# A change to a kernel

A Trainium2 kernel in raw Bass. Each change is traced through the code before it is run; then its result is given, and at the end why.

## The inputs

From the reference program:

~~~python
D_MODEL = 1024
BATCH = 1
SEQ = 512
DEPTH = 1
N_MEM = 256
A_HEADS = 8
HEAD_DIM = 64
A_WIDTH = A_HEADS * HEAD_DIM
IDX_HEADS = 4
IDX_DIM = 64
TOPK_MAX = 256
Q_BLOCK = 128
B_GROUPS = 8
B_WIDTH = D_MODEL - A_WIDTH
CONV_B_WIDTH = 31
MIX_WIDTH = A_WIDTH + B_WIDTH
ROPE_THETA = 500000.0
ROT_DIM = HEAD_DIM // 4
CROSS_HEADS = 4
CROSS_HEAD_DIM = D_MODEL // CROSS_HEADS
D_FF = 2816
FFN_CONV_WIDTH = 3
EPS = 1e-6
IN_SPLITS = (A_WIDTH, HEAD_DIM, HEAD_DIM, IDX_HEADS * IDX_DIM, IDX_DIM, IDX_HEADS, 2 * B_WIDTH)
IN_COLS = sum(IN_SPLITS)
DEPTH_2 = 2
SSM_GROUP = 16
N_GROUPS = D_MODEL // SSM_GROUP
SSM_STATE = 64
N_HEADS = 16
HEAD_DIM_2 = D_MODEL // N_HEADS
ATTN_DIM = N_HEADS * HEAD_DIM_2
D_FF_2 = 4 * D_MODEL
N_A_LAYERS = DEPTH_2 // 2
N_B_LAYERS = DEPTH_2 - N_A_LAYERS
RMS_EPS = 1e-6
DT_MIN = 1e-3
DT_MAX = 1e-1
_drawn_inputs = setup_inputs
def setup_inputs(seed=0):
    out = dict(first_inputs(seed))
    for name, value in second_inputs(seed + 1).items():
        if name != "x":
            out[name + "_2"] = value
    return out
def setup_inputs(seed=0):
    import zlib
    import numpy as np
    out = dict(_drawn_inputs(seed))
    spreads = {}
    factors = {'norm_mix_g': 3.052,
     'conv_b_b': 2.751,
     'ln_b_g': 4.911,
     'ln_b_b': 5.279,
     'norm_cross_g': 8.0,
     'norm_mem_g': 8.0,
     'norm_ffn_g': 3.635,
     'ffn_conv_b': 5.258,
     'ssm_a_re_2': 8.0,
     'ssm_b_re_2': 3.432,
     'ssm_b_im_2': 3.433,
     'ssm_c_re_2': 3.363,
     'ssm_c_im_2': 3.439}
    for name, (base, spread) in spreads.items():
        noise = np.random.default_rng([zlib.crc32(name.encode()), seed]).standard_normal(out[name].shape)
        drawn = base * np.exp(spread * noise) if base else spread * noise
        out[name] = __import__('jax').numpy.asarray(drawn.astype(out[name].dtype))
    for name, factor in factors.items():
        out[name] = (out[name] * factor).astype(out[name].dtype)
    return out
~~~

## The kernel

This version passes the check below. Parts that the changes do not touch are left out, as marked.

~~~python
from contextlib import ExitStack
import numpy as np
import concourse.bass as bass
from concourse import mybir
F32 = mybir.dt.float32
F32R = mybir.dt.float32r
I32 = mybir.dt.int32
ALU = mybir.AluOpType
ACT = mybir.ActivationFunctionType
AX = mybir.AxisListType.X
P = 128
T = 512
TB = T // P
D = 1024
KC = D // P
# ... lines 16 to 33 left out
LAG = 4
# ... lines 35 to 46 left out
START = {}
NUNITS = 0
for _name, _c in ORDER:
    START[_name] = NUNITS
# ... lines 51 to 69 left out
STAGED = {"sparse": 0, "cross": 4, "fox": 8}
HALVES = {"sparse": 1, "cross": 9, "fox": 17}
# ... lines 72 to 90 left out
def build_program(nc, A, out):
    ctx = ExitStack()
    with ctx:
        first = (nc.sbuf_base + 127) // 128 * 128
        def at(name, shape, dt, offset):
            return nc.alloc_sbuf_tensor_at(name, shape, dt, offset=first + offset)
# ... lines 97 to 101 left out
        PH = at("PH", [P, KC, T], F32R, 16384)
        PL = at("PL", [P, KC, T], F32R, 32768)
# ... lines 104 to 123 left out
        CST = at("CST", [P, NCST], F32, 194560)
# ... lines 125 to 164 left out
        JP = 32
        BB = at("BB", [P, 2, JP, 16], F32, 139264)
        CC = at("CC", [P, 2, JP, 16], F32, 143360)
        PW = at("PW", [P, 2, LAG + 1, JP], F32, 147456)
        UT = at("UT", [P, 2, JP], F32, 149760)
        RHO = at("RHO", [P, JP], F32, 150016)
        LAM = at("LAM", [P, 3, JP], F32, 150144)
        SW = at("SW", [P, 10, JP], F32, 150528)
        S5ROW = at("S5ROW", [JP, 3, P], F32, 151808)
# ... lines 174 to 182 stand in the diff
        SPV = at("SPV", [P, 2, 4, NM], F32, 32768)
        VR = at("VR", [P, 2, 4, NM], F32, 36864)
        WR = at("WR", [P, 2, 4, NM], F32, 40960)
        GC = at("GC", [P, 2, LAG + 1, 4, 16], F32, 45056)
        CL = at("CL", [P, 2, 2, LAG + 1, 4, 2, 16], F32, 155648)
        GT = at("GT", [P, 2, LAG, 4, 16], F32, 165888)
# ... lines 189 to 216 left out
        IDENT, ROTM, TRI, ONES = (CST[:, i * P:(i + 1) * P] for i in range(4))
# ... lines 218 to 226 left out
        FOUR = ctx.enter_context(nc.psum_tensor("FOUR", [P, 4, 512], F32))
        S = [FOUR[:, 0, :], FOUR[:, 1, :]]
        TR = [FOUR[:, 2, :], FOUR[:, 3, :]]
        O = bank("O")
# ... lines 231 to 235 left out
        unit_done = sem("unit_done")
# ... lines 237 to 267 left out
        row_in, c_in, b_in, row_t, row_out, c_t, c_out = (
            sem(n) for n in ("s5_row_in", "s5_c_in", "s5_b_in", "s5_row_t", "s5_row_out", "s5_c_t", "s5_c_out"))
        angle_ready, sin_cos, den_inv, params = (
            sem(n) for n in ("angle_ready", "sin_cos", "den_inv", "s5_params"))
# ... lines 272 to 289 left out
        pv_done = sem("pv_done")
        cvs_in, k_lo = sem("cvs_in"), sem("k_lo")
        staged = sem("staged")
        o_hi, o_lo = sem("o_hi"), sem("o_lo")
        def weights(name):
            return A[name].rearrange("l (c p) n -> (l c) p n", p=P).rearrange("c p n -> p c n")
# ... lines 296 to 300 left out
        w_kvf = A["w_kvf_2"].rearrange("(c p) n -> p c n", p=P)
        w_up2 = [A["mlp_w1_2"][l].rearrange("(c p) n -> p c n", p=P) for l in range(2)]
        w_down2 = [A["mlp_w2_2"][l].rearrange("(c p) n -> p c n", p=P) for l in range(2)]
# ... lines 304 to 311 left out
        def keys(kind, t):
            return NMEM if kind == "cross" else (t % TB + 1) * P
        SLOTS = {"sparse": 4, "cross": 2, "fox": 4}
        AHEAD = {"sparse": 3, "cross": 2, "fox": 3}
        SIZE = {"sparse": 8, "cross": 4, "fox": 8}
        OUT = {"sparse": (QH, QL), "cross": (QH, QL), "fox": (PH, PL)}
        def unit_at(name, i, s, g=0):
            return START[name] + 2 * i + s
        block = ctx.enter_context(nc.Block())
        @block.sync
        def _(sp):
            def load(u, s, src):
                if not isinstance(u, int) or u >= 2:
                    sp.wait_ge(w_lo, u - 1)
                sp.dma_start(RAW[:, s, 0:src.shape[1], :], src).then_inc(w_landed[s], 16)
            sp.dma_start(CST[:], A["constants"]).then_inc(cst_in, 16)
            sp.dma_start(XROW[:], A["x"][0].rearrange("(b p) d -> p b d", p=P)).then_inc(x_in, 16)
            sp.dma_start(MROW[:], A["mem"][0].rearrange("(b p) d -> p b d", p=P)).then_inc(mem_in, 16)
            for s in range(2):
                load(s, s, w_in[:, :, (GA, GG)[s]:(GA, GG)[s] + P])
            with sp.Fori(1, 4) as i:
                for s in range(2):
                    load(unit_at("glu", i, s), s, w_in[:, :, bass.ds(i * P + (GA, GG)[s], P)])
# ... lines 335 to 341 stand in the diff
                    sp.wait_ge(branch_lo, BCH)
# ... lines 343 to 355 stand in the diff
                        load(unit_at(f"ffn{g}", i, s), s, w[:, :, bass.ds(i * P + g * P, P)])
                with sp.Fori(0, 4) as i:
                    for s in range(2):
                        load(unit_at(f"down{g}", i, s), s, w_down[:, g:g + n, bass.ds(i * 2 * P + s * P, P)])
            def loads(name, n, w, rows=slice(0, KC), first=0):
                with sp.Fori(0, n // 2) as i:
                    for s in range(2):
                        load(unit_at(name, i, s), s, w[:, rows, bass.ds(i * 2 * P + (s * P + first), P)])
# ... lines 364 to 367 left out
            with sp.Fori(0, 8) as i:
                for s in range(2):
                    load(unit_at("s5glu", i, s), s, w_glu[:, :, bass.ds(i * P + s * D, P)])
            mlp(0)
            sp.wait_ge(fw_zero, 1)
            for j in range(4):
                sp.dma_start(FWR[:, :, 32 * j:32 * j + NHEAD], w_kvf[:, :, 2 * D:2 * D + NHEAD]).then_inc(fw_in, 16)
                sp.dma_start(BF[32 * j:32 * j + NHEAD, :], A["b_f_2"].rearrange("(h o) -> h o", o=1)).then_inc(fw_in, 16)
# ... lines 376 to 379 left out
            for c in range(KC):
                sp.wait_ge((y_even, y_odd)[c % 2], c // 2 + 1)
                sp.dma_start(out[0].rearrange("(b p) d -> p b d", p=P)[:, :, c * P:(c + 1) * P],
                             YROW[:, :, c * P:(c + 1) * P]).then_inc(stored, 16)
            sp.wait_ge(stored, 16 * KC)
        @block.scalar
        def _(act):
            def round_weights(u, s):
                act.wait_ge(w_landed[s], (u - s) * 8 + 16)
                if not isinstance(u, int) or u >= 2:
                    act.wait_ge(unit_done, u - 1)
# ... lines 391 to 405 left out
            act.dma_start(POSI[:], A["positions"].to_broadcast([P, T])).then_inc(pos_in, 16)
            for name, rows, t in VECTORS:
                r = COLUMN[name][1]
                flat = A[name] if len(A[name].shape) == 1 else A[name].rearrange(
                    "a b -> (a b)") if len(A[name].shape) == 2 else A[name].rearrange("a b c -> (a b c)")
                act.dma_start(VROW[r:r + rows, t, :], flat.rearrange("(r p) -> r p", p=P)).then_inc(vec_in, 16)
            act.wait_ge(cst_in, 16)
            act.activation(IDR[:], IDENT, ACT.Copy).then_inc(cst_r, 1)
# ... lines 414 to 453 left out
            for half in range(2):
                act.activation(VSH[0][:, :, half, half * 64:half * 64 + 64],
                               S[0][:, 0:TB * 64].rearrange("p (b f) -> p b f", b=TB), ACT.Copy).then_inc(v_hi, 1)
# ... lines 457 to 459 left out
            for n in range(3 * IDXH):
# ... lines 461 to 464 left out
                act.activation(E[:, n % 2, 0:nk], S[n % 2][:, 0:nk], ACT.Relu).then_inc(index_relu, 1)
            for name, to in (("memk", KM), ("memv", VM)):
                with act.Fori(0, 4) as i:
                    for s in range(2):
                        u = unit_at(name, i, s)
                        round_weights(u + 1, 1 - s)
                        act.wait_ge(unit_done, u + 1)
# ... lines 472 to 479 left out
            def turned_high(kind, c, t):
                n, qb, kb = TILES[kind] + SIZE[kind] * c + t, t % TB, keys(kind, t) // P
                act.wait_ge(t_ready, n + 5)
                if qb == 0:
                    act.wait_ge(pv_done, HALVES[kind] + 2 * c + t // TB)
# ... lines 485 to 504 left out
            def attend(kind, n_groups):
                size, ahead = SIZE[kind], 2
                def group(c, b, first, last):
                    n = TILES[kind] + size * c
                    for t in range(size):
                        if not last or t + ahead < size:
                            exponentials(kind, n + t + ahead, t + ahead)
                        turned_high(kind, c, t)
                        if t == 0 and not first:
                            out_high(kind, c - 1)
                        if t == 1 and kind == "cross" and not last:
                            heads_high(c + 1, 1 - b)
                        if t == size - 2 and not last:
                            values_high(kind, c + 1, 1 - b)
                if kind == "cross":
                    heads_high(0, 0)
                values_high(kind, 0, 0)
                for t in range(ahead):
                    exponentials(kind, TILES[kind] + t, t)
                groups(act, n_groups, group)
                out_high(kind, n_groups - 1)
            def high_out(bank_, to, k):
                act.wait_ge(pv_done, k)
# ... lines 528 to 531 left out
            for j in range(2):
                act.wait_ge(diag_used, 4 * j + 4)
                act.activation(CV[2 + j][:], (ST, O)[j][:], ACT.Identity, bias=column("conv_b_b", 2 + j))\
                   .then_inc(conv_pe, 1)
            act.sem_inc(e_done, 4)
            attend("sparse", 4)
# ... lines 538 to 548 left out
            def residual(name, norm, gain, hi, i, g=None):
                for s in range(2):
                    u = START[name] + 2 * i + s
                    c = 2 * i + s
                    round_weights(u + 1, 1 - s)
                    prepare(norm, c, gain, hi[:, bass.ds(c, 1), :], s, (unit_out, u + 1))
            residual("out", "cross", "norm_cross_g", PH, 0)
            with act.Fori(1, 4) as i:
                residual("out", "cross", "norm_cross_g", PH, i)
            def plain(name, i, norm=None):
                for s in range(2):
                    round_weights(unit_at(name, i, s) + 1, 1 - s)
                    if s == 0 and norm:
                        standard_deviation(norm)
# ... lines 563 to 574 stand in the diff
                    for s in range(2):
                        round_weights(unit_at(f"ffn{g}", i, s) + 1, 1 - s)
                        if s == 0 and isinstance(i, int):
                            standard_deviation("ffn")
                    act.wait_ge(gate_conv, g + i + 1)
                    act.activation(H1[:], H1[:], ACT.Silu).then_inc(gate_act, 1)
                    hidden(hid_ready, i, H2[:], g + i + 1)
                if g == 0:
                    ffn(0)
                with act.Fori(g == 0, n) as i:
                    ffn(i)
# ... lines 586 to 597 left out
            def mixer_input(c, b):
# ... lines 599 to 601 left out
                act.activation(UC[:, b, :].rearrange("p (i m) -> p m i", i=LAG),
                               UN[:, b, :].rearrange("p (m i) -> p m i", i=LAG), ACT.Copy)\
                   .then_inc(uc_ready, 1)
            def mixer(c, b, more):
# ... lines 606 to 608 left out
                for j in range(4):
                    rows = slice(32 * j, 32 * j + 32)
                    act.activation(KB[rows, b, :, 32 * j:32 * j + 32],
                                   O[rows, 0:32 * LAG].rearrange("p (k c) -> p k c", k=LAG), ACT.Copy).then_inc(kb_in, 1)
# ... lines 613 to 639 left out
            with act.Fori(0, 4) as i:
                for b in range(2):
# ... lines 642 to 644 left out
                    act.wait_ge(unit_done, unit_at("s5glu", c, 1) + 1)
# ... lines 646 to 682 left out
            def kv(i, b):
# ... lines 684 to 688 left out
                if b == 0 and isinstance(i, int):
                    act.wait_ge(unit_done, START["kv"])
# ... lines 691 to 703 left out
            act.wait_ge(unit_done, START["wo"])
# ... lines 705 to 720 left out
        def _(pool):
            def remainder(u, s):
                pool.wait_ge(w_hi, u + 1)
                pool.tensor_tensor(WL[:, s], RAW[:, s], WH[:, s], ALU.subtract).then_inc(w_lo, 1)
# ... lines 725 to 742 left out
            for j in range(8):
                remainder(START["in"] + j + 1, (j + 1) % 2)
                if j in (2, 3):
                    pool.wait_ge(u_hi, j - 1)
                    pool.tensor_tensor(UL[:, j - 2, :], U[:, j, :], UH[:, j - 2, :], ALU.subtract).then_inc(u_lo, 1)
# ... lines 748 to 750 left out
            def diagonals(j):
# ... lines 752 to 755 left out
                for to, w in ((DGH, WCH), (DGL, WCL)):
                    taps = w[:].rearrange("p (k c) -> p k c", c=BCH)[:, first:first + n, c]
                    ins = pool.tensor_tensor(to[j % 2][:, 0:n, :], IDENT[:, None, :].to_broadcast([P, n, P]),
                                             taps.bitcast(F32)[:, :, None].to_broadcast([P, n, P]), ALU.mult)
                ins.then_inc(diag_ready, 1)
            for j in range(8):
                rows = P if j not in (0, 3) else 64
                pool.wait_ge(rot_done, j + 1)
                pool.tensor_tensor(DS[0:rows, j, :], DS[0:rows, j, :], COS[0:rows, :], ALU.mult).then_inc(rope_cos, 1)
            pool.wait_ge(v_hi, 3)
            pool.tensor_tensor(KSL[0][:], KD[:, 1, :], KSH[0][:], ALU.subtract).then_inc(k_lo, 1)
# ... lines 767 to 782 left out
            def queries(c, b, first, last):
# ... lines 784 to 786 left out
                pool.tensor_tensor(AQL[b][:], DS[:, bass.ds(c + 4, 1), :], AQH[b][:], ALU.subtract).then_inc(staged, 1)
# ... lines 788 to 790 left out
            for c in range(BCH):
                pool.wait_ge(branch_hi, c + 1)
                pool.tensor_tensor(QL[:, 4 + c, :], CV[c][:], QH[:, 4 + c, :], ALU.subtract).then_inc(branch_lo, 1)
            def residual(name, norm, i, last=False):
                for s in range(2):
                    if not last or s == 0:
                        remainder(START[name] + 2 * i + s + 1, 1 - s)
                    add_square(norm, 2 * i + s, s)
            residual("out", "cross", 0)
            with pool.Fori(1, 4) as i:
                residual("out", "cross", i)
# ... lines 802 to 805 left out
            pool.tensor_copy(S5ROW[:, 2, :].rearrange("j (g p) -> j g p", g=2),
                             DTROW[:, :, None].to_broadcast([JP, 2, 64])).then_inc(row_out, 1)
            def heads_low(c, b, first, last):
                pool.wait_ge(q_hi, 2 * c + 1)
                pool.tensor_tensor(CQL[b][:], QT[:, bass.ds(2 * c, 2), :], CQH[b][:], ALU.subtract)
                pool.wait_ge(q_hi, 2 * c + 2)
                pool.tensor_tensor(CKL[b][:], KM[:, bass.ds(2 * c, 2), :], CKH[b][:], ALU.subtract).then_inc(staged, 1)
# ... lines 813 to 870 stand in the diff
            pool.memset(G[:, 0:2], 0.0).then_inc(g_zero, 1)
            for g, n in FFN_GROUPS:
                with pool.Fori(0, n) as i:
                    for s in range(2):
                        remainder(unit_at(f"ffn{g}", i, s) + 1, 1 - s)
                if g != FFN_GROUPS[-1][0]:
                    with pool.Fori(0, 4) as i:
                        for s in range(2):
                            remainder(unit_at(f"down{g}", i, s) + 1, 1 - s)
# ... lines 880 to 885 stand in the diff
            pool.nop().then_inc(zeroed, 1)
            for c in range(KC):
                add_square("s5", c, c % 2)
            def generate(c, b):
                four = bass.ds(4 * c, 4)
                if not isinstance(c, int) or c >= 2:
                    pool.wait_ge(k_mm, c - 1)
                for ri in range(2):
                    for j in range(2):
                        a = PW[:, j if ri == 0 else 1 - j, 0:LAG, four][:, :, :, None].to_broadcast([P, LAG, 4, 16])
                        d = BB[:, j, four, :][:, None, :, :].to_broadcast([P, LAG, 4, 16])
                        pool.tensor_tensor(GT[:, j], a, d, ALU.mult)
                    pool.drain()
                    for g in range(2):
                        rows = slice(64 * g, 64 * g + 64)
                        pool.tensor_tensor(W1T[b][rows, :, ri, :, g, :], GT[rows, 0], GT[rows, 1],
                                           (ALU.subtract, ALU.add)[ri])
                    pool.drain()
                pool.nop().then_inc(gen_ready, 1)
            def generate_c(c, b):
# ... lines 906 to 908 left out
                for ri in range(2):
                    for j in range(2):
                        a = PW[:, j if ri == 0 else 1 - j, :, four][:, :, :, None].to_broadcast([P, LAG + 1, 4, 16])
                        d = CC[:, j, four, :][:, None, :, :].to_broadcast([P, LAG + 1, 4, 16])
                        pool.tensor_tensor(GC[:, j], a, d, ALU.mult)
                    pool.drain()
                    for g in range(2):
                        rows = slice(64 * g, 64 * g + 64)
                        pool.tensor_tensor(CL[rows, b, ri, :, :, g, :], GC[rows, ri], GC[rows, 1 - ri],
                                          (ALU.add, ALU.subtract)[ri])
                    pool.drain()
                pool.nop().then_inc(cl_ready, 1)
# ... lines 921 to 958 left out
            pool.tensor_tensor(FWL[:], FWR[:], FWH[:], ALU.subtract).then_inc(fw_lo, 1)
# ... lines 960 to 965 left out
            def heads(c, b, first, last):
# ... lines 967 to 972 left out
                for half in range(2):
# ... lines 974 to 976 left out
                    pool.drain().then_inc(staged, 1)
                    if half == 0:
                        pool.wait_ge(v_t, 5 + c)
                        pool.tensor_copy(VS[:], VT[:, bass.ds(c, 1), :]).then_inc(cvs_in, 1)
# ... lines 981 to 991 left out
        def _(pe):
            def unit(u, s, xh, xl, n=T, kc=KC, chunks=None):
# ... lines 994 to 1004 left out
                mm.then_inc(unit_done, 1)
# ... lines 1006 to 1045 left out
            for j in range(8):
                rows = P if j not in (0, 3) else 64
                pe.wait_ge(unit_out, START["in"] + j + 1)
# ... lines 1049 to 1061 left out
            for n in range(3 * IDXH):
                qb, h = n // IDXH + 1, n % IDXH
                rows = slice(h % 2 * 64, h % 2 * 64 + 64)
                if n >= 2:
                    pe.wait_ge(index_relu, n - 1)
                pe.matmul(S[n % 2][:, 0:(qb + 1) * P], DS[rows, 1 + h // 2, qb * P:(qb + 1) * P],
                          KD[rows, 0, 0:(qb + 1) * P], start=True, stop=True).then_inc(index_mm, 1)
# ... lines 1069 to 1077 left out
            def scores(kind, c, b, t):
# ... lines 1079 to 1082 left out
                if kind == "fox" and t % TB == 0:
                    pe.wait_ge(staged, STAGED[kind] + 2 * c + t // TB + 1)
                elif t == 0:
                    pe.wait_ge(staged, STAGED[kind] + c + 1)
# ... lines 1087 to 1090 left out
                else:
                    rows = slice(half * 64, half * 64 + 64)
# ... lines 1093 to 1108 left out
            def values(kind, c, b, half):
                pe.wait_ge(pt_lo, TILES[kind] + SIZE[kind] * c + 4 * half + 6)
                if kind == "cross":
                    pe.wait_ge(v_lo, c + 3)
                    pe.wait_ge(o_lo, PAIRS["cross"] + 2 * c)
                    for m in range(2):
# ... lines 1115 to 1117 left out
                        mm.then_inc(pv_done, 1)
# ... lines 1119 to 1127 left out
                mm.then_inc(pv_done, 1)
            def turn_values(kind, c, first):
                if kind == "cross":
                    pe.wait_ge(cvs_in, c + 1)
# ... lines 1132 to 1138 left out
                if kind == "fox":
                    pe.wait_ge(cvs_in, c + 5)
# ... lines 1141 to 1145 left out
            def attend(kind, n_groups):
                size, ahead = SIZE[kind], AHEAD[kind]
                halves = size // TB
                def group(c, b, first, last):
                    for t in range(size):
                        if t + ahead < size:
                            scores(kind, c, b, t + ahead)
                        elif not last:
                            scores(kind, c + 1, 1 - b, t + ahead - size)
                        turn(kind, c, t)
                        if t == 0 and not first:
                            values(kind, c - 1, 1 - b, halves - 1)
                        if t == TB:
                            values(kind, c, b, 0)
                        if t == size // 2 and not last:
                            turn_values(kind, c + 1, False)
                turn_values(kind, 0, True)
                for t in range(ahead):
                    scores(kind, 0, 0, t)
                groups(pe, n_groups, group)
                values(kind, n_groups - 1, 1, halves - 1)
            pe.wait_ge(u_lo, 2)
            for j in range(8):
                c, first = j // 4, j % 4 * TAPS
                n = min(TAPS, CONVW - first)
                out_ = (ST, O)[c][:]
# ... lines 1172 to 1178 left out
            pe.sem_inc(pv_done, 1)
            pe.wait_ge(sel_ready, TB)
            pe.wait_ge(k_lo, 1)
            attend("sparse", 4)
            pe.wait_ge(conv_done, 2)
            pe.wait_ge(conv_pe, 2)
            for c in range(BCH):
                mm = pe.matmul(S[0][:], ONES, CV[c][:], start=(c == 0), stop=(c == BCH - 1))
# ... lines 1187 to 1194 left out
            def normed(name, norm, xh, xl, pairs):
                unit(START[name], 0, xh, xl, chunks=(op_lo, NOPERAND[norm]))
                column_sums(norm)
                unit(START[name] + 1, 1, xh, xl)
                spread_scales(norm)
                with pe.Fori(1, pairs) as i:
# ... lines 1201 to 1209 stand in the diff
                ri, first = j // 2, j % 2 * 4
                if j >= 2:
                    pe.wait_ge(c_out, j - 1)
                for k in range(4):
                    mm = pe.transpose(TR[j % 2][:, k * P:(k + 1) * P],
# ... lines 1215 to 1221 stand in the diff
                    unit(unit_at("oc", i, s), s, QH, QL)
            for g, n in FFN_GROUPS:
                if g == 0:
                    normed("ffn0", "ffn", PH, PL, n)
                else:
                    with pe.Fori(0, n) as i:
                        for s in range(2):
                            unit(unit_at(f"ffn{g}", i, s), s, PH, PL)
                unit(START[f"down{g}"], 0, QH, QL, kc=n, chunks=(hid_lo, g))
                unit(START[f"down{g}"] + 1, 1, QH, QL, kc=n)
# ... lines 1232 to 1238 left out
            def turn_b(c, b):
                pe.wait_ge(gen_ready, c + 1)
                for k in range(2):
                    for m in range(4):
                        mm = pe.transpose(ACC[k % 2][:, m * P:(m + 1) * P],
                                          W1T[b][:, 2 * k + m // 2, m % 2].rearrange("p a b c -> p (a b c)"), IDENT)
                    mm.then_inc(w1_t, 1)
            def kernel_lags(c, b):
# ... lines 1247 to 1249 left out
                for j in range(4):
                    for ri in range(2):
                        mm = pe.matmul(O[32 * j:32 * j + 32, 0:32 * LAG].rearrange("p (k c) -> p k c", k=LAG),
                                       W1T[b][:, 0, ri, j].rearrange("p a b -> p (a b)"),
                                       CL[:, b, ri, 0:LAG, j].rearrange("p k a b -> p k (a b)"),
                                       start=(ri == 0), stop=(ri == 1))
                mm.then_inc(k_mm, 1)
            UCv = UC[:].rearrange("p b (i m) -> p b i m", i=LAG)
            def state_inputs(c, b):
# ... lines 1259 to 1262 left out
                for i in range(LAG):
                    for ri in range(2):
                        for j in range(4):
                            rows = slice(32 * j, 32 * j + 32)
                            mm = pe.matmul(FOUR[:, j, ri * NM:ri * NM + NM], W1[rows, 2 * (LAG - 1 - i) + ri, :],
                                           UCv[rows, b, i, :], start=(i == 0 and ri == 0), stop=(i == LAG - 1),
# ... lines 1269 to 1325 left out
            pe.wait_ge(o_lo, PAIRS["fox"] + 8)
# ... lines 1327 to 1338 left out
        def _(dve):
# ... lines 1340 to 1350 left out
            def scales(norm, n):
# ... lines 1352 to 1358 left out
                dve.tensor_tensor(DIAG[:].rearrange("p (b t) -> p b t", b=TB),
                                  IDENT[:, None, :].to_broadcast([P, TB, P]),
                                  R4[:, :, None].to_broadcast([P, TB, P]), ALU.mult).then_inc(st_diag, 1)
# ... lines 1362 to 1385 left out
            for c in range(KC):
                dve.wait_ge(mem_hi, c + 1)
                dve.scalar_tensor_tensor(ML[:, c, :], S[c % 2][:, 0:NMEM], column("norm_mem_g", c), MH[:, c, :],
                                         ALU.mult, ALU.subtract).then_inc(mem_lo, 1)
# ... lines 1390 to 1408 left out
            def glu(i):
# ... lines 1410 to 1412 left out
                dve.wait_ge(unit_done, u + 1)
                dve.tensor_tensor(TA, ACC[0][:], RS[:], ALU.mult).then_inc(unit_out, 1)
                dve.wait_ge(unit_done, u + 2)
# ... lines 1416 to 1437 left out
            for j in range(8):
                u = START["in"] + j
                dve.wait_ge(unit_done, u + 1)
# ... lines 1441 to 1444 left out
            for j in range(8):
                rows = P if j not in (0, 3) else 64
# ... lines 1447 to 1452 left out
                dve.tensor_tensor(to, DS[0:rows, j, :], E[0:rows, j % 2, :], ALU.add).then_inc(rope_done, 1)
            dve.wait_ge(wi_t, 1)
            dve.tensor_scalar(WI[:].rearrange("p b h -> p (b h)"), O[:, 0:TB * 4], 0.5, None, ALU.mult)
            for half in range(2):
                cols = slice(half * 64, half * 64 + 64)
                dve.wait_ge(v_hi, 2)
                dve.tensor_tensor(VSL[0][:, :, half, cols], S[0][:, 0:TB * 64].rearrange("p (b f) -> p b f", b=TB),
                                  VSH[0][:, :, half, cols], ALU.subtract).then_inc(v_lo, 1)
# ... lines 1461 to 1495 left out
            def turned_low(n, t, qb, kb):
                to = (slice(None), slice(0, kb), slice(qb * P, (qb + 1) * P))
                dve.wait_ge(pt_hi, n + 1)
                dve.tensor_tensor(PTL[to], TT[t % 2][:, 0:kb * P].rearrange("p (k q) -> p k q", q=P), PTH[to],
                                  ALU.subtract).then_inc(pt_lo, 1)
            def low_out(bank_, lo, hi, k):
                dve.wait_ge(o_hi, k + 1)
                dve.tensor_tensor(lo, bank_[:], hi, ALU.subtract).then_inc(o_lo, 1)
# ... lines 1504 to 1508 left out
            def values_low(kind, c, b):
# ... lines 1510 to 1513 left out
                if kind == "fox":
                    dve.wait_ge(v_hi, 9 + 2 * c)
                    for half in range(2):
                        cols = slice(half * 64, half * 64 + 64)
                        dve.tensor_tensor(VSL[b][:, :, half, cols],
                                          ST[:].rearrange("p (b h f) -> p b h f", b=TB, h=2)[:, :, half, :],
                                          VSH[b][:, :, half, cols], ALU.subtract).then_inc(v_lo, 1)
            def attend(kind, n_groups):
                size, ahead = SIZE[kind], 2
                def low_tile(c, t):
                    turned_low(TILES[kind] + size * c + t, t, t % TB, keys(kind, t) // P)
                def group(c, b, first, last):
                    n = TILES[kind] + size * c
                    for t in range(size):
                        divide(kind, n + t, t)
                        if t == 0 and not first:
                            low_tile(c - 1, size - 1)
                        if not last or t + ahead < size:
                            negative_max(kind, n + t + ahead, t + ahead)
                        if t:
                            low_tile(c, t - 1)
                        if t == 1 and not first:
                            out_low(kind, c - 1)
                        if t == size - 1 and not last:
                            values_low(kind, c + 1, 1 - b)
                values_low(kind, 0, 0)
                for t in range(ahead):
                    negative_max(kind, TILES[kind] + t, t)
                groups(dve, n_groups, group)
                low_tile(n_groups - 1, size - 1)
                out_low(kind, n_groups - 1)
            dve.sem_inc(pt_lo, 2)
            attend("sparse", 4)
            dve.wait_ge(mean_sum, 1)
            for c in range(BCH):
                dve.scalar_tensor_tensor(CV[c][:], S[0][:], -1.0 / (BCH * P), CV[c][:], ALU.mult, ALU.add)\
# ... lines 1550 to 1553 left out
            def residual(name, norm, gain, hi, lo, i):
                for s in range(2):
                    c = 2 * i + s
                    x = X[:, bass.ds(c, 1), :]
                    dve.wait_ge(unit_done, START[name] + c + 1)
                    dve.tensor_tensor(x, x, ACC[s][:], ALU.add).then_inc(unit_out, 1)
                    low(norm, c, gain, hi[:, bass.ds(c, 1), :], lo[:, bass.ds(c, 1), :])
            with dve.Fori(0, 4) as i:
                residual("out", "cross", "norm_cross_g", PH, PL, i)
            scales("cross", D)
            def scaled(name, i, to, k=1.0):
                for s in range(2):
                    u = unit_at(name, i, s)
                    dve.wait_ge(unit_done, u + 1)
                    dve.scalar_tensor_tensor(to[:, bass.ds(2 * i + s, 1), :], ACC[s][:], k, RS[:], ALU.mult, ALU.mult)\
# ... lines 1569 to 1576 stand in the diff
                    rows = slice(64 * g, 64 * g + 64)
                    src = TR[j % 2][rows, :].rearrange("p (j g c) -> p j g c", g=2, c=16)[:, :, g, :]
                    ins = dve.tensor_scalar(CC[rows, j // 2, j % 2 * 16:j % 2 * 16 + 16, :], src, (1.0, -1.0)[j // 2],
                                            None, ALU.mult)
                ins.then_inc(c_out, 1)
            w = [SW[:, k, :] for k in range(10)]
            def exponential(out, x, n, r, q):
# ... lines 1584 to 1591 left out
                dve.tensor_scalar(POW2[:], n, 127.0, float(2 ** 23), ALU.add, ALU.mult)
                dve.drain()
                dve.tensor_scalar(q, r, 1.0 / 5040, None, ALU.mult)
                for k in (720.0, 120.0, 24.0, 6.0, 2.0, 1.0):
                    dve.drain()
                    dve.scalar_tensor_tensor(q, q, 1.0 / k, r, ALU.add, ALU.mult)
# ... lines 1598 to 1603 stand in the diff
            dve.tensor_tensor(w[7], LAM[:, 0, :], LAM[:, 0, :], ALU.mult)
            dve.tensor_tensor(w[8], LAM[:, 1, :], LAM[:, 1, :], ALU.mult)
            dve.drain()
            dve.tensor_tensor(w[7], w[7], w[8], ALU.add)
            dve.tensor_scalar(w[3], w[1], 1.0 / (2.0 * np.pi), MAGIC, ALU.mult, ALU.add)
            dve.drain()
            dve.reciprocal(w[8], w[7]).then_inc(den_inv, 1)
            dve.tensor_scalar(w[3], w[3], -MAGIC, None, ALU.add)
            for part in TWO_PI:
                dve.drain()
                dve.scalar_tensor_tensor(w[1], w[3], -part, w[1], ALU.mult, ALU.add)
            dve.drain()
# ... lines 1616 to 1633 stand in the diff
                n, m = 2 ** k, JP // parts
                pairs = slice(part * m, part * m + m)
                TMP = at(f"TMP{k}{part}", [P, 2, m, n], F32, 155648 + 6208)
                for ri in range(2):
                    for j in range(2):
                        u = UT[:, j if ri == 0 else 1 - j, pairs, None].to_broadcast([P, m, n])
                        dve.tensor_tensor(TMP[:, j], ET[:, j, pairs, 0:n], u, ALU.mult)
                    dve.drain()
                    dve.tensor_tensor(ET[:, ri, pairs, n:2 * n], TMP[:, 0], TMP[:, 1], (ALU.subtract, ALU.add)[ri])
                    dve.drain()
                if 2 * n < NM and part == parts - 1:
                    t = [SW[:, j, :] for j in range(3)]
                    dve.tensor_tensor(t[0], UT[:, 0, :], UT[:, 0, :], ALU.mult)
                    dve.tensor_tensor(t[1], UT[:, 1, :], UT[:, 1, :], ALU.mult)
                    dve.tensor_tensor(t[2], UT[:, 0, :], UT[:, 1, :], ALU.mult)
                    dve.drain()
                    dve.tensor_tensor(UT[:, 0, :], t[0], t[1], ALU.subtract)
                    dve.tensor_scalar(UT[:, 1, :], t[2], 2.0, None, ALU.mult)
                    dve.drain()
            def hidden_low(k, x, value, hi=QH, lo=QL):
                dve.wait_ge(hid_hi, value)
                dve.tensor_tensor(lo[:, bass.ds(k, 1), :], x, hi[:, bass.ds(k, 1), :], ALU.subtract).then_inc(hid_lo, 1)
            scales("ffn", D)
            dve.wait_ge(g_zero, 1)
            for g, n in FFN_GROUPS:
                turn_table(g // 4)
                with dve.Fori(0, n) as i:
                    u = unit_at(f"ffn{g}", i, 0)
                    f = i + g
                    dve.wait_ge(unit_done, u + 1)
# ... lines 1664 to 1668 left out
                    dve.drain()
                    dve.scalar_tensor_tensor(H1[:], G[:, 2:2 + T], column("ffn_conv_w", f + 2 * FC), H1[:], ALU.mult, ALU.add)\
                       .then_inc(gate_conv, 1)
                    dve.wait_ge(unit_done, u + 2)
                    dve.tensor_tensor(H2[:], ACC[1][:], RS[:], ALU.mult).then_inc(unit_out, 1)
                    dve.drain()
# ... lines 1675 to 1680 stand in the diff
                    x = X[:, bass.ds(2 * i + s, 1), :]
                    dve.wait_ge(unit_done, unit_at(f"down{g}", i, s) + 1)
                    dve.tensor_tensor(x, x, ACC[s][:], ALU.add).then_inc(unit_out, 1)
                if g == FFN_GROUPS[-1][0]:
                    for j in range(KC):
                        down(j // 2, j % 2)
# ... lines 1687 to 1705 left out
            def mixer(c, b, more):
# ... lines 1707 to 1709 left out
                for ri, (x, y, op) in enumerate(((0, 1, ALU.add), (1, 0, ALU.subtract))):
                    dve.tensor_tensor(RT[:, 0], FOUR[:, :, x * NM:x * NM + NM], cos, ALU.mult)
                    ins = dve.tensor_tensor(RT[:, 1], FOUR[:, :, y * NM:y * NM + NM], sin, ALU.mult)
                    if ri:
                        ins.then_inc(l_used, 1)
                    dve.drain()
                    dve.tensor_tensor(VR[:, ri], RT[:, 0], RT[:, 1], op)
                    dve.drain()
                dve.tensor_copy(RHOT[:, :, 1:NM], RHO[:, four, None].to_broadcast([P, 4, NM - 1]))
                dve.drain()
                for ri in range(2):
                    dve.tensor_tensor_scan(WR[:, ri].rearrange("p a b -> p (a b)"), RHOT[:].rearrange("p a b -> p (a b)"),
                                           VR[:, ri].rearrange("p a b -> p (a b)"), 0.0, ALU.mult, ALU.add)
# ... lines 1723 to 1726 left out
                for ri, (x, y, op) in enumerate(((0, 1, ALU.subtract), (1, 0, ALU.add))):
# ... lines 1728 to 1730 left out
                    dve.tensor_tensor(SPV[:, ri, :, 1:NM], RT[:, 0, :, 0:NM - 1], RT[:, 1, :, 0:NM - 1], op)
                    dve.drain()
                dve.nop().then_inc(sp_ready, 1)
# ... lines 1734 to 1755 left out
            with dve.Fori(0, 8) as c:
                u = unit_at("s5glu", c, 0)
                x = X[:, bass.ds(c, 1), :]
                dve.wait_ge(unit_done, u + 1)
# ... lines 1760 to 1766 left out
            def mlp(l, hi, lo):
                norm = f"mlp{l}"
                for g in range(GROUPS):
                    with dve.Fori(0, 4) as i:
                        for s in range(2):
                            k = 2 * i + s
                            h = (H1, H2)[s]
                            dve.wait_ge(unit_done, unit_at(f"up{l}{g}", i, s) + 1)
# ... lines 1775 to 1779 left out
                    if g < GROUPS - 1:
                        with dve.Fori(0, 4) as i:
                            for s in range(2):
                                x = X[:, bass.ds(2 * i + s, 1), :]
                                dve.wait_ge(unit_done, unit_at(f"dn{l}{g}", i, s) + 1)
# ... lines 1785 to 1791 left out
            for j, to in enumerate((KT, VT)):
                with dve.Fori(0, 4) as i:
                    for s in range(2):
                        c = 2 * i + s
                        dve.wait_ge(unit_done, START["kv"] + j * 8 + c + 1)
# ... lines 1797 to 1826 left out
            with dve.Fori(0, 4) as i:
                for s in range(2):
                    x = X[:, bass.ds(2 * i + s, 1), :]
                    dve.wait_ge(unit_done, unit_at(f"dn1{GROUPS - 1}", i, s) + 1)
# ... lines 1831 to 1861 left out
~~~

## The check

Each version is built for the chip and then run in the instruction-level simulator with its race detector on. The run must end, and the outputs must be finite and agree with the reference within bounds. A version can fail by a data race, a semaphore race, a deadlock, NaN or inf, wrong values, a read of memory that it has not written, or a refusal by the build. The simulator fills memory that was never written with NaN and refuses most reads of bytes that still belong to an earlier tile.

## Change 1, to the kernel above

~~~diff
--- before.py
+++ after.py
@@ -174,9 +174,9 @@
         POW2 = at("POW2", [P, JP], I32, 153600)
         DTROW = at("DTROW", [JP, 2], F32, 153344)
         ET = at("ET", [P, 2, JP, NM], F32, 106496)
-        CROW = at("CROW", [P, 2, KC, 2, 64], F32, 16384)
-        BRAW = at("BRAW", [P, 2, JP, 16], F32, 24576)
-        BT = at("BT", [P, 2, JP, 16], F32, 28672)
+        CROW = at("CROW", [P, 2, KC, 2, 64], F32, 122880)
+        BRAW = at("BRAW", [P, 2, JP, 16], F32, 131072)
+        BT = at("BT", [P, 2, JP, 16], F32, 155648)
         W1T = [at(f"W1T{b}", [P, LAG, 2, 4, 2, 16], F32, 16384 + 4096 * b) for b in range(2)]
         W1 = at("W1", [P, 2 * LAG, P], F32, 24576)
         KB = at("KB", [P, 2, LAG, P], F32, 28672)
@@ -335,7 +335,18 @@
             for j, c in enumerate(IN_COLS):
                 load(START["in"] + j, j % 2, w_in[:, :, c:c + P])
             for name, w in (("memk", w_k), ("memv", w_v), ("out", w_out), ("qc", w_qc), ("oc", w_oc)):
-                with sp.Fori(0, 4) as i:
+                if name == "oc":
+                    for s in range(2):
+                        load(START[name] + s, s, w[:, :, s * P:(s + 1) * P])
+                    sp.wait_ge(staged, STAGED["fox"])
+                    sp.wait_ge(cvs_in, 4)
+                    for ri, x in enumerate(("ssm_b_re_2", "ssm_b_im_2")):
+                        sp.dma_start(BRAW[:, ri], A[x][0].rearrange("(j g) p c -> (g p) j c", g=2)).then_inc(b_in, 16)
+                    for ri, x in enumerate(("ssm_c_re_2", "ssm_c_im_2")):
+                        rows = A[x][0].rearrange("(k g) c p -> (g c) k p", k=KC)
+                        for twice in range(2):
+                            sp.dma_start(CROW[:, ri, :, twice, :], rows).then_inc(c_in, 16)
+                with sp.Fori(name == "oc", 4) as i:
                     for s in range(2):
                         load(unit_at(name, i, s), s, w[:, :, bass.ds(i * 2 * P + s * P, P)])
                 if name == "qc":
@@ -343,13 +354,6 @@
                     for j, x in enumerate(("ssm_a_re_2", "ssm_a_im_2")):
                         sp.dma_start(S5ROW[:, j, :], A[x][0].rearrange("(j g) p -> j (g p)", g=2)).then_inc(row_in, 16)
                     sp.dma_start(DTROW[:], A["ssm_log_dt_2"][0].rearrange("(j g) -> j g", g=2)).then_inc(row_in, 16)
-                    sp.wait_ge(unit_done, START["oc"])
-                    for ri, x in enumerate(("ssm_b_re_2", "ssm_b_im_2")):
-                        sp.dma_start(BRAW[:, ri], A[x][0].rearrange("(j g) p c -> (g p) j c", g=2)).then_inc(b_in, 16)
-                    for ri, x in enumerate(("ssm_c_re_2", "ssm_c_im_2")):
-                        rows = A[x][0].rearrange("(k g) c p -> (g c) k p", k=KC)
-                        for twice in range(2):
-                            sp.dma_start(CROW[:, ri, :, twice, :], rows).then_inc(c_in, 16)
             for g, n in FFN_GROUPS:
                 with sp.Fori(0, n) as i:
                     for s, w in enumerate((w_gate, w_up)):
@@ -563,12 +567,13 @@
             plain("qc", 0, "cross")
             with act.Fori(1, 4) as i:
                 plain("qc", i)
+            attend("cross", 4)
+            residual("oc", "ffn", "norm_ffn_g", PH, 0)
+            residual("oc", "ffn", "norm_ffn_g", PH, 1)
             act.wait_ge(angle_ready, 1)
             act.activation(SW[:, 4, :], SW[:, 1, :], ACT.Sin)
             act.activation(SW[:, 6, :], SW[:, 9, :], ACT.Sin).then_inc(sin_cos, 1)
-            attend("cross", 4)
-            residual("oc", "ffn", "norm_ffn_g", PH, 0)
-            with act.Fori(1, 4) as i:
+            with act.Fori(2, 4) as i:
                 residual("oc", "ffn", "norm_ffn_g", PH, i)
             for g, n in FFN_GROUPS:
                 def ffn(i):
@@ -813,58 +818,6 @@
                 pool.wait_ge(v_t, c + 1)
                 pool.tensor_copy(CVS[:], VM[:, bass.ds(2 * c, 2), :]).then_inc(cvs_in, 1)
             groups(pool, 4, heads_low)
-            def mul(out, a, b):
-                pool.tensor_tensor(out, a, b, ALU.mult)
-            def wide(x):
-                return x[:, :, None].to_broadcast([P, JP, 16])
-            LBR, LBI = PW[:, 0, 1, :], PW[:, 1, 1, :]
-            t = [SW[:, k, :] for k in range(10)]
-            pool.wait_ge(sin_cos, 1)
-            mul(LBR, t[2], t[6])
-            mul(LBI, t[2], t[4])
-            pool.tensor_copy(UT[:, 0, :], t[6])
-            pool.tensor_copy(UT[:, 1, :], t[4])
-            pool.memset(PW[:, 0, 0, :], 1.0)
-            pool.memset(PW[:, 1, 0, :], 0.0)
-            for k in range(1, LAG):
-                pool.drain()
-                mul(t[0], PW[:, 0, k, :], LBR)
-                mul(t[1], PW[:, 1, k, :], LBI)
-                mul(t[2], PW[:, 0, k, :], LBI)
-                mul(t[3], PW[:, 1, k, :], LBR)
-                pool.drain()
-                pool.tensor_tensor(PW[:, 0, k + 1, :], t[0], t[1], ALU.subtract)
-                pool.tensor_tensor(PW[:, 1, k + 1, :], t[2], t[3], ALU.add)
-            for k in range(2):
-                pool.drain()
-                mul(t[0], UT[:, 0, :], UT[:, 0, :])
-                mul(t[1], UT[:, 1, :], UT[:, 1, :])
-                mul(t[2], UT[:, 0, :], UT[:, 1, :])
-                pool.drain()
-                pool.tensor_tensor(UT[:, 0, :], t[0], t[1], ALU.subtract)
-                pool.tensor_scalar(UT[:, 1, :], t[2], 2.0, None, ALU.mult)
-            pool.wait_ge(den_inv, 1)
-            pool.tensor_scalar(t[4], LBR, -1.0, None, ALU.add)
-            pool.drain()
-            mul(t[0], t[4], LAM[:, 0, :])
-            mul(t[1], LBI, LAM[:, 1, :])
-            mul(t[2], LBI, LAM[:, 0, :])
-            mul(t[3], t[4], LAM[:, 1, :])
-            pool.drain()
-            pool.tensor_tensor(t[5], t[0], t[1], ALU.add)
-            pool.tensor_tensor(t[6], t[2], t[3], ALU.subtract)
-            pool.drain()
-            mul(t[5], t[5], t[8])
-            mul(t[6], t[6], t[8])
-            pool.drain()
-            pool.wait_ge(b_in, 32)
-            for ri, (x, y, op) in enumerate(((t[5], t[6], ALU.subtract), (t[6], t[5], ALU.add))):
-                mul(BT[:, 0], wide(x), BRAW[:, 0])
-                mul(BT[:, 1], wide(y), BRAW[:, 1])
-                pool.drain()
-                pool.tensor_tensor(BB[:, ri], BT[:, 0], BT[:, 1], op)
-                pool.drain()
-            pool.nop().then_inc(params, 1)
             residual("oc", "ffn", 0)
             with pool.Fori(1, 4) as i:
                 residual("oc", "ffn", i)
@@ -880,6 +833,7 @@
             residual(f"down{g}", "final", 0)
             with pool.Fori(1, 4) as i:
                 residual(f"down{g}", "final", i)
+            pool.wait_ge(params, 1)
             for x in (W1T[0], W1T[1], KB, CL, SPV, RHOT):
                 pool.memset(x[:], 0.0)
             pool.drain()
@@ -1201,9 +1155,10 @@
                     for s in range(2):
                         unit(unit_at(name, i, s), s, xh, xl)
             normed("qc", "cross", PH, PL, 4)
+            attend("cross", 4)
             pe.wait_ge(row_out, 1)
             for j in range(3):
-                mm = pe.transpose(O[:, j * JP:(j + 1) * JP], S5ROW[:, j, :], IDENT[0:JP, 0:JP])
+                mm = pe.transpose(S[1][:, j * JP:(j + 1) * JP], S5ROW[:, j, :], IDENT[0:JP, 0:JP])
             mm.then_inc(row_t, 1)
             pe.wait_ge(c_in, 64)
             for j in range(4):
@@ -1215,7 +1170,6 @@
                                       CROW[:, ri, first + k, :, :].rearrange("p a b -> p (a b)"), IDENT)
                 mm.then_inc(c_t, 1)
             pe.wait_ge(c_out, 4)
-            attend("cross", 4)
             pe.wait_ge(o_lo, PAIRS["cross"] + 8)
             with pe.Fori(0, 4) as i:
                 for s in range(2):
@@ -1569,8 +1523,9 @@
                        .then_inc(unit_out, 1)
             with dve.Fori(0, 4) as i:
                 scaled("qc", i, QT, 1.0 / 16)
+            attend("cross", 4)
             dve.wait_ge(row_t, 1)
-            dve.tensor_copy(LAM[:].rearrange("p a b -> p (a b)"), O[:, 0:3 * JP])
+            dve.tensor_copy(LAM[:].rearrange("p a b -> p (a b)"), S[1][:, 0:3 * JP])
             for j in range(4):
                 dve.wait_ge(c_t, j + 1)
                 for g in range(2):
@@ -1598,6 +1553,7 @@
                 dve.drain()
                 dve.scalar_tensor_tensor(out, q, 1.0, POW2[:].bitcast(F32), ALU.add, ALU.mult)
                 dve.drain()
+            residual("oc", "ffn", "norm_ffn_g", PH, PL, 0)
             exponential(LAM[:, 2, :], LAM[:, 2, :], w[3], w[4], w[5])
             dve.tensor_tensor(w[0], LAM[:, 0, :], LAM[:, 2, :], ALU.mult)
             dve.tensor_tensor(w[1], LAM[:, 1, :], LAM[:, 2, :], ALU.mult)
@@ -1616,18 +1572,71 @@
             dve.tensor_scalar(w[1], w[1], PI_BELOW, -PI_BELOW, ALU.min, ALU.max)
             dve.drain()
             dve.scalar_tensor_tensor(w[9], w[1], -1.0, w[1], ALU.mult, ALU.max)
+            residual("oc", "ffn", "norm_ffn_g", PH, PL, 1)
             exponential(w[2], w[0], w[3], w[4], w[5])
             dve.tensor_scalar(w[9], w[9], -1.0, float(np.pi / 2), ALU.mult, ALU.add)
             dve.tensor_tensor(w[3], w[2], w[2], ALU.mult)
             dve.drain()
             dve.tensor_tensor(RHO[:], w[3], w[3], ALU.mult)
             dve.drain().then_inc(angle_ready, 1)
-            attend("cross", 4)
-            with dve.Fori(0, 4) as i:
-                residual("oc", "ffn", "norm_ffn_g", PH, PL, i)
+            residual("oc", "ffn", "norm_ffn_g", PH, PL, 2)
+            def mul(out, a, b):
+                dve.tensor_tensor(out, a, b, ALU.mult)
+            def wide(x):
+                return x[:, :, None].to_broadcast([P, JP, 16])
+            LBR, LBI = PW[:, 0, 1, :], PW[:, 1, 1, :]
+            t = [SW[:, k, :] for k in range(10)]
+            dve.wait_ge(sin_cos, 1)
+            mul(LBR, t[2], t[6])
+            mul(LBI, t[2], t[4])
+            dve.tensor_copy(UT[:, 0, :], t[6])
+            dve.tensor_copy(UT[:, 1, :], t[4])
+            dve.memset(PW[:, 0, 0, :], 1.0)
+            dve.memset(PW[:, 1, 0, :], 0.0)
+            for k in range(1, LAG):
+                dve.drain()
+                mul(t[0], PW[:, 0, k, :], LBR)
+                mul(t[1], PW[:, 1, k, :], LBI)
+                mul(t[2], PW[:, 0, k, :], LBI)
+                mul(t[3], PW[:, 1, k, :], LBR)
+                dve.drain()
+                dve.tensor_tensor(PW[:, 0, k + 1, :], t[0], t[1], ALU.subtract)
+                dve.tensor_tensor(PW[:, 1, k + 1, :], t[2], t[3], ALU.add)
+            for k in range(2):
+                dve.drain()
+                mul(t[0], UT[:, 0, :], UT[:, 0, :])
+                mul(t[1], UT[:, 1, :], UT[:, 1, :])
+                mul(t[2], UT[:, 0, :], UT[:, 1, :])
+                dve.drain()
+                dve.tensor_tensor(UT[:, 0, :], t[0], t[1], ALU.subtract)
+                dve.tensor_scalar(UT[:, 1, :], t[2], 2.0, None, ALU.mult)
+            dve.drain()
+            residual("oc", "ffn", "norm_ffn_g", PH, PL, 3)
+            def discretised():
+                dve.wait_ge(den_inv, 1)
+                dve.tensor_scalar(t[4], LBR, -1.0, None, ALU.add)
+                dve.drain()
+                mul(t[0], t[4], LAM[:, 0, :])
+                mul(t[1], LBI, LAM[:, 1, :])
+                mul(t[2], LBI, LAM[:, 0, :])
+                mul(t[3], t[4], LAM[:, 1, :])
+                dve.drain()
+                dve.tensor_tensor(t[5], t[0], t[1], ALU.add)
+                dve.tensor_tensor(t[6], t[2], t[3], ALU.subtract)
+                dve.drain()
+                mul(t[5], t[5], t[8])
+                mul(t[6], t[6], t[8])
+                dve.drain()
+                dve.wait_ge(b_in, 32)
+                for ri, (x, y, op) in enumerate(((t[5], t[6], ALU.subtract), (t[6], t[5], ALU.add))):
+                    mul(BT[:, 0], wide(x), BRAW[:, 0])
+                    mul(BT[:, 1], wide(y), BRAW[:, 1])
+                    dve.drain()
+                    dve.tensor_tensor(BB[:, ri], BT[:, 0], BT[:, 1], op)
+                    dve.drain()
+                dve.nop().then_inc(params, 1)
             def turn_table(k, part=0, parts=1):
                 if k == 0:
-                    dve.wait_ge(params, 1)
                     dve.memset(ET[:, 0, :, 0], 1.0)
                     dve.memset(ET[:, 1, :, 0], 0.0)
                     dve.drain()
@@ -1675,6 +1684,8 @@
                     dve.wait_ge(gate_act, f + 1)
                     dve.tensor_tensor(H2[:], H2[:], H1[:], ALU.mult).then_inc(hid_ready, 1)
                     hidden_low(i, H2[:], f + 1)
+                if g == 0:
+                    discretised()
                 if g != FFN_GROUPS[-1][0]:
                     turn_table(g // 4 + 1)
                 def down(i, s):
~~~

### Trace

1. Hunks in order.
 - Addresses: CROW to 122880, BRAW to 131072, BT to 155648; ET stays at 106496.
 - SP: for "oc", two unrolled loads, waits on `staged` and `cvs_in`, then the BRAW and CROW DMAs (`b_in`, `c_in`), then `Fori(1, 4)`. The old DMA block and its `unit_done` wait go.
 - ACT: `attend("cross")` and residuals 0 and 1 now precede the `angle_ready` wait and the two Sin activations.
 - Pool: the parameter arithmetic goes; `wait_ge(params, 1)` is added before the memsets of W1T, KB, CL, SPV and RHOT.
 - PE: `attend` precedes the S5 transposes; the row transposes use S[1] instead of O.
 - DVE: `attend` comes first; residuals are interleaved with the arithmetic, which now runs on DVE; `discretised()` is called after the g = 0 hidden loop; `turn_table(0)` loses its `params` wait.

2. Bytes per partition. NM is T/LAG = 128, consistent with the `n:2*n` doubling and the `2 * n < NM` test. ET is 2*32*128*4 = 32768 bytes, 106496 to 139264. Its ri = 0 half ends at 122880; its ri = 1 half is 122880 to 139264. CROW is 2*8*2*64*4 = 8192 bytes, 122880 to 131072. BRAW is 2*32*16*4 = 4096 bytes, 131072 to 135168. BT is 4096 bytes, 155648 to 159744. CROW and BRAW therefore both lie in ET's ri = 1 half. BT ends below TMP at 155648 + 6208 = 161856 and shares its start with CL.

3. Is BT safe against CL? BT is last read by DVE in `discretised()`, followed by a drain and `dve.nop().then_inc(params, 1)`. Pool waits for `params` 1 before its memset of CL. That closes it. Other users of 155648 are in left-out declarations.

4. May the SP DMAs land while cross attention still uses its old inputs? STAGED["fox"] is 8, which is 4 sparse increments plus 4 from `heads_low`. Pool's c-th `heads_low` waits for `q_hi` 2c+1 before reading QT and for 2c+2 before reading KM, so `staged` 8 follows the eighth `q_hi`; `cvs_in` 4 follows the last VM copy. The printed readers of QT, KM and VM on Pool are covered. The buffers' addresses are left out.

5. Can SP's new waits deadlock? Loads oc+0 and oc+1 are issued before them. ACT's qc loop rounds units through oc+0, and residual 0 first rounds oc+1, so attention needs nothing beyond those two loads. Pool's qc remainders reach the first oc unit, which satisfies load oc+1's wait. Cross attention finishes, and SP continues with oc+2. No cycle.

6. Does the sine handoff deadlock? DVE runs residual 0, then residual 1, then raises `angle_ready`. ACT runs residuals 0 and 1 (c = 0 to 3), rounding through oc+4, before waiting. DVE's residual 2 needs units oc+4 and oc+5. ACT performs Sin and enters residual i = 2, which rounds oc+5 first. DVE waits for `sin_cos` only after residual 2. Residual 3 follows on both. The order closes.

7. PSUM. The row transposes write S[1] after PE's final `values`, which waits for the last `pt_lo` of cross, itself behind the score tiles. DVE reads S[1] before the CROW copies. PE waits for `c_out` 4 before any oc unit or later statistics, so S[1] cannot be overwritten earlier. TR[j % 2] reuse at j = 2, 3 waits for `c_out` 1, 2. No collision found here.

8. DVE scratch. ACT writes w[4] and w[6]; residual 2 intervenes on DVE without touching SW, and `sin_cos` gates the first use. The products use t[0..3]. Of SW and the parameters, `turn_table(0)` changes t[0..2] and UT only, while `discretised()` needs LBR, LBI, LAM and t[8] of them; t[4] is recomputed. The drain before residual 3 settles the UT writes. These survive.

9. When is ET first written relative to BRAW's read? For g = 0 the order on DVE is `turn_table(g // 4)`, i.e. `turn_table(0)`, then the `Fori(0, n)` hidden loop, then `discretised()`. With k = 0 the writes are `dve.memset(ET[:, 1, :, 0], 0.0)` and then column 1 through `ET[:, ri, pairs, n:2 * n]` with n = 1. Element ET[:, 1, j, n] is at 122880 + 512j + 4n. For j = 0 it hits CROW; for j = 16 it is 131072, exactly BRAW[:, 0, 0, 0:2]; for j = 23 it is 134656, BRAW[:, 1, 24, 0:2]; for j = 31 it is 138752, past BRAW.

10. Does CROW survive long enough? PE waits for `c_in` 64, transposes, and DVE waits for `c_t` 1 to 4 before its copies and everything after. Both DMA writes and PE reads of CROW are therefore ordered before the memset. CROW closes.

11. Does the same hold for BRAW? Its DMAs raise only `b_in`. The printed wait is `dve.wait_ge(b_in, 32)`, inside `discretised()`, after `turn_table(0)`. The removed `dve.wait_ge(params, 1)` used to carry Pool's `b_in` wait into `turn_table(0)`. The `c_in` wait covers the four CROW DMAs, issued later on the same SP queue. The Trainium skill's DMA page, "Queues, rings and completion order", states that completion is not FIFO per issuing engine, and its "Two DMAs through the same engine are not ordered" says only the completion semaphore gives an order. So no printed wait on `b_in` stands before the DVE memset of bytes 131072 onward: likely an unordered write against write.

12. If BRAW happens to land early, as it likely does in time, the memset and doubling overwrite elements 0 and 1 of pairs 0, 8, 16, 24 in both real and imaginary parts. `discretised()` multiplies those into BB with zeros and turn factors in place of B. That is finite and wrong on every schedule.

13. Weighing: deadlock and PSUM suspicions closed. The overlap of BRAW with ET's second half is certain. The missing `b_in` order should be reported by the race detector during the run, before outputs are compared; wrong values are the second reading, should the detector take same-queue DMAs as ordered. The forecast is a data race between the BRAW DMAs and `turn_table(0)`.

Verdict before the run: it fails with a data race (chance of passing: 3 in 100).

### Result

The version read memory that it had not written, or went out of bounds.

~~~text
RuntimeError: Attempt to read data for sbuf tensor BRAW_135 (id: 92) accessed memory that's potentially conflicting with
  - ET_133 (line 96, 
~~~

## Trying a fix

Steps 9 and 12 found this: BRAW_135 is the tile read in `discretised()`, and ET_133 is the tile whose columns 0 and 1 `turn_table(0)` wrote over it. The message is cut after "line 96". A repair must put every BRAW read before ET's first write.

~~~diff
--- before.py
+++ after.py
@@ -1666,5 +1666,6 @@
             dve.wait_ge(g_zero, 1)
             for g, n in FFN_GROUPS:
-                turn_table(g // 4)
+                if g:
+                    turn_table(g // 4)
                 with dve.Fori(0, n) as i:
                     u = unit_at(f"ffn{g}", i, 0)
@@ -1687,4 +1688,5 @@
                 if g == 0:
                     discretised()
+                    turn_table(0)
                 if g != FFN_GROUPS[-1][0]:
                     turn_table(g // 4 + 1)
~~~

Group 0 now reads BRAW after `b_in` 32, drains, then writes ET, so the refused read disappears. The doublings keep their order, and `discretised()` needs nothing from UT. No semaphore count changes. The main risk is BT at 155648: TMP's 6208-byte offset suggests left-out FFN buffers below it, likely G, H1 and H2. If G's zeroed columns lie under BT, later groups fail. Chance of passing: 68 in 100.

The patched version read memory that it had not written, or went out of bounds.

~~~text
RuntimeError: Attempt to read data for sbuf tensor G_120 (id: 77) accessed memory that's potentially conflicting with
  - BT_136 (line 96, 
~~~

### A second try, on top of the first

The first fault is gone: the run passes the BRAW reads and stops at a second one that it hid. The tile read is now G_120, and BT_136 is the tile in conflict; the message is cut after "line 96". The change moved BT to 155648, so it covers 155648 to 159744. Pool zeroes `G[:, 0:2]` once, before all groups, and `g_zero` is awaited once. Group 0 uses G, then `discretised()` writes BT, and group 8 or its like reads G's first two columns again with no new memset. G's address is left out, but it likely starts at 155648. BT needs bytes nobody holds between group 0 and ET's first write. CROW's first 4096 bytes, from 122880, qualify: PE's reads of CROW precede `c_t` 4, which DVE has awaited, and BRAW starts only at 131072.

~~~diff
--- before.py
+++ after.py
@@ -177,5 +177,5 @@
         CROW = at("CROW", [P, 2, KC, 2, 64], F32, 122880)
         BRAW = at("BRAW", [P, 2, JP, 16], F32, 131072)
-        BT = at("BT", [P, 2, JP, 16], F32, 155648)
+        BT = at("BT", [P, 2, JP, 16], F32, 122880)
         W1T = [at(f"W1T{b}", [P, LAG, 2, 4, 2, 16], F32, 16384 + 4096 * b) for b in range(2)]
         W1 = at("W1", [P, 2 * LAG, P], F32, 24576)
~~~

BT now spans 122880 to 126976, below BRAW and inside ET's second half. DVE writes and reads it, drains, and only then runs `turn_table(0)`, so ET is never read through it. G's zeros survive all groups, and TMP and CL no longer meet BT. The remaining risk is a third hidden fault in left-out users of ET's range or in the later Pool handoff; the printed orders argue against both. Chance of passing: 87 in 100.

The patched version passed the check.

The run confirms that both refused reads are gone; the patched version was not run on a chip. The patch cures both faults, though BRAW and now BT still lie in ET's range and are kept apart from it by order alone. It gives up `turn_table(0)` ahead of group 0's hidden loop, and BT's address. The first try's "must put every BRAW read before ET's first write" is too strong, since BRAW outside ET's range would do too. The second try's "TMP and CL no longer meet BT" is wrong about TMP: TMP starts at 161856 and the old BT ended at 159744, so only CL met BT. G's exact start was a guess at a left-out line. The message names G but not its columns, and the lines that refill the rest of G are left out too, so that the zeroed columns are the bytes refused is inferred.

## Why change 1 failed

The check's printed rule, which refuses a read of bytes that still belong to an earlier tile, decides both faults. Before the change BRAW stood at 24576 and BT at 28672, both outside ET, and `turn_table` waited for `params`, which Pool raised after its last BRAW read.

The second fault falls under the same rule: a value written once for all groups, here `pool.memset(G[:, 0:2], 0.0)`, survives only if no scratch is written over it between the groups. The old BT address kept it apart from G.

A chip would be harmed too: by the code's addresses and DVE's program order, ET values replace entries of B before they are used whenever the BRAW DMAs have landed before `turn_table(0)`. Where BT covers G's zeroed columns, products of B take the place of the zeros that later groups read. This was not run on a chip.

The trace in hindsight. Steps 9 and 12 found the first overlap with the right arithmetic; step 13 ranked it wrongly. It called the overlap certain, yet forecast a race and put wrong values second. It never tested the read `mul(BT[:, 0], wide(x), BRAW[:, 0])` against the check's printed rule. That read follows ET's writes in DVE's own order, so it meets the rule when the DMAs land before those writes.

Step 3 compared BT with CL and left the other users of 155648 open. The second fault lay there: the first patched run showed BT in conflict with G, whose first two columns are zeroed once.

Step 11 is right that no printed wait on `b_in` stands before ET's first write, and the Trainium skill's DMA page gives a kernel author only a DMA's own completion semaphore to wait on. The message reports no race there. In the patched version the `b_in` wait precedes ET's first write. Step 4 checked only Pool's readers before the SP DMAs; the patched version passed with SP's waits unchanged.

Step 12 says wrong on every schedule but argues only the early landing. A DMA that lands after ET's writes would overwrite ET columns instead, which is also wrong.

To carry over. When a staging or scratch buffer is moved into another tile's address range, or its consumer is moved later, compare its last read with the other tile's first write, initialising memset included, and its own writes with every later read of that tile that expects bytes written before them. Values set once before a loop count as live until their last read. If the overwriting comes first on the same engine, test the overwritten read against the checker's refusal as well as for a possible race.
